# A change to a kernel

A Trainium2 kernel in raw Bass. Each change is traced through the code before it is run; then its result is given, and at the end why.

## The inputs

From the reference program:

~~~python
D_MODEL = 1024
BATCH = 1
SEQ = 256
DEPTH = 2
GRID_W = 64
CTX_LEN = 256
HEAD_DIM = 64
N_HEADS_TOTAL = D_MODEL // HEAD_DIM
A_HEADS = N_HEADS_TOTAL // 2
A_KV_HEADS = A_HEADS // 4
A_REP = A_HEADS // A_KV_HEADS
B_HEADS = N_HEADS_TOTAL // 4
C_HEADS = N_HEADS_TOTAL // 4
DIFF_DIM = HEAD_DIM // 2
WIN_H_MAX = 8
WIN_W = 16
Q_BLOCK = 128
FFN_DIM = ((8 * D_MODEL // 3 + 127) // 128) * 128
ROPE_THETA = 10000.0
EPS = 1e-6
IN_SIZES = (A_HEADS * HEAD_DIM, A_KV_HEADS * HEAD_DIM, A_KV_HEADS * HEAD_DIM,
            B_HEADS * HEAD_DIM, B_HEADS * HEAD_DIM, B_HEADS * HEAD_DIM,
            C_HEADS * HEAD_DIM, C_HEADS * HEAD_DIM, C_HEADS * HEAD_DIM)
IN_COLS = A_HEADS * HEAD_DIM + 2 * A_KV_HEADS * HEAD_DIM + 3 * B_HEADS * HEAD_DIM + 3 * C_HEADS * HEAD_DIM
N_META = 16
BLOCK = 128
N_PAD = BLOCK - N_META
FOX_HEADS = 8
FOX_HEAD_DIM = D_MODEL // 16
FOX_WIDTH = FOX_HEADS * FOX_HEAD_DIM
GLA_HEADS = 4
GLA_WIDTH = D_MODEL // 2
GLA_DK = GLA_DV // 2
def setup_inputs(seed=0):
    out = dict(first_inputs(seed))
    for name, value in second_inputs(seed + 1).items():
        if name != "x":
            out[name + "_2"] = value
    return out
def setup_inputs(seed=0):
    import zlib
    import numpy as np
    out = dict(_drawn_inputs(seed))
    spreads = {}
    factors = {'g_norm1': 8.0,
     'gq_a': 8.0,
     'gk_a': 8.0,
     'gq_b': 8.0,
     'gk_b': 8.0,
     'rpb_b': 8.0,
     'gq_c': 8.0,
     'gk_c': 8.0,
     'lambda_q1': 6.446,
     'lambda_k1': 5.477,
     'lambda_q2': 5.983,
     'lambda_k2': 3.208,
     'g_subln': 22.815,
     'g_norm2': 5.505,
     'conv_b': 5.971,
     'g_gla_out_2': 95.966,
     'g_post_ffn1_2': 24.032,
     'g_pre_ffn2_2': 22.549,
     'g_post_ffn2_2': 45.577,
     'w_alpha_up_2': 4.149,
     'b_alpha_2': 8.0,
     'b_f_2': 64.0,
     'g_pre_ffn1_2': 8.0,
     'g_pre_mix_2': 8.0,
     'g_post_mix_2': 26.657}
    for name, (base, spread) in spreads.items():
        noise = np.random.default_rng([zlib.crc32(name.encode()), seed]).standard_normal(out[name].shape)
        drawn = base * np.exp(spread * noise) if base else spread * noise
        out[name] = __import__('jax').numpy.asarray(drawn.astype(out[name].dtype))
    for name, factor in factors.items():
        out[name] = (out[name] * factor).astype(out[name].dtype)
    return out
~~~

## The kernel

This version passes the check below. Parts that the changes do not touch are left out, as marked.

~~~python
import math
from contextlib import ExitStack
import numpy as np
import concourse.bass as bass
from concourse import mybir
F32 = mybir.dt.float32
F32R = mybir.dt.float32r
I32 = mybir.dt.int32
ALU = mybir.AluOpType
ACT = mybir.ActivationFunctionType
AX = mybir.AxisListType
P = 128
D = 1024
KT = D // P
FT = 22
TX = 256
TC = 256
T1 = TX + TC
NMETA = 16
T2 = NMETA + TX
# ... lines 21 to 23 left out
CH = KT * P
ADA_RING = 8
AHEAD = 3
GROUP = 3
# ... lines 28 to 62 left out
class Step:
    def __init__(self, i, k, unroll):
        self.i, self.k, self.unroll, self.j = i, k, unroll, i * unroll + k
    def over(self, base, d):
        return self.i * (self.unroll // d) + (base + self.k) // d
def steps(eng, n, unroll, peel=0, tail=0):
    turns = n // unroll
    if turns - peel < 2:
        peel = turns
# ... lines 72 to 85 left out
        self.name, self.source, self.n, self.tiles, self.n0, self.g0 = name, source, n, tiles, n0, g0
def plan():
# ... lines 88 to 97 left out
    stages, n0, g0 = {}, 0, 0
    for name, source, n, tiles in spec:
        stages[name] = Stage(name, source, n, tiles, n0, g0)
        n0 += n
        g0 += tiles
# ... lines 103 to 110 left out
def build_program(nc, io):
# ... lines 112 to 114 left out
    with ctx:
        top = [0]
        def sb(name, shape, dtype=F32, at=None):
            size = 4 * int(np.prod(shape[1:]))
            size = -(-size // 32) * 32
            if at is None:
                at = top[0]
                top[0] += size
            return nc.alloc_sbuf_tensor_at(name, [P] + list(shape[1:]), dtype, offset=base + at)
        slab_bytes = 212832
        slab = ctx.enter_context(nc.sbuf_tensor("slab", [P, slab_bytes // 4], F32))
# ... lines 126 to 133 stand in the diff
        ident = sb("ident", [P, P])
        ones = sb("ones", [P, P])
        cols = sb("cols", [P, n_rows])
        eps_col = sb("eps_col", [P, 1])
# ... lines 138 to 140 left out
        lam = sb("lam", [P, 2, 8])
        ada_sel = sb("ada_sel", [P, 2])
        silu_c = sb("silu_c", [P, KT, 2])
        hmax = sb("hmax", [P, 2, 2])
# ... lines 145 to 152 stand in the diff
        first_top = top[0]
        top[0] = ffn_top
        nsq0 = sb("nsq0", [P, KT, T2])
        nrstd0 = sb("nrstd0", [P, 3, T2])
        assert top[0] <= first_top
        top[0] = arena
# ... lines 159 to 163 left out
        top[0] = arena
        c_turn = sb("c_turn", [P, 2, 4, P])
        top[0] = arena + 4 * T1 * (FT - 2)
        products_a = sb("products_a", [P, 2, 512])
        top[0] = arena + 4 * T1 * (2 * FT - 4)
        weights_a = sb("weights_a", [P, 2, CH])
        assert top[0] == ffn_top
        weights_b = nc.alloc_sbuf_tensor_at("weights_b", [P, 2, CH], F32, offset=base + h_at)
        products_b = nc.alloc_sbuf_tensor_at("products_b", [P, 2, 512], F32, offset=base + h_at + 8 * CH)
        top[0] = arena
        rows_in = sb("rows_in", [P, n_rows // P, P])
        top[0] = arena
        qkL = nc.alloc_sbuf_tensor_at("qkL", [P, 13, T1], F32R, offset=base + top[0])
# ... lines 177 to 212 left out
        silu2 = sb("silu2", [P, 2, T2])
        act32b = sb("act32b", [P, 2, T2])
# ... lines 215 to 263 left out
        ps = ctx.enter_context(nc.psum_tensor("ps", [P, 8, BANK], F32))
        def sem(name):
            return ctx.enter_context(nc.semaphore(name))
# ... lines 267 to 269 left out
        weights_loaded = [sem(f"weights_loaded{slot}") for slot in range(2)]
# ... lines 271 to 281 left out
        bank_free = [sem(f"bank_free{b}") for b in range(4)]
# ... lines 283 to 296 left out
        lam_prod = sem("lam_prod")
        lam_sum = sem("lam_sum")
        lam_exp = sem("lam_exp")
        mod_ready = sem("mod_ready")
        sq_ready = sem("sq_ready")
# ... lines 302 to 307 stand in the diff
        last_pair = sem("last_pair")
        t_ready = sem("t_ready")
        hh_ready = sem("hh_ready")
        h_ready = sem("h_ready")
        x_ready = sem("x_ready")
# ... lines 313 to 333 left out
        pair_l = sem("pair_l")
# ... lines 335 to 412 left out
        before = None
# ... lines 414 to 422 left out
        order = sorted(norms.values(), key=lambda n: n.idx)
        split_before, post_before = {}, {}
# ... lines 425 to 465 left out
        PAIRS = (6, 7, 0, 1, 2, 3, 4, 5)
# ... lines 467 to 491 left out
        def head_tiles(l):
            tq = T1 if l == 0 else TX
# ... lines 494 to 514 left out
        S = stages
        pair0 = {"up0": 0, "up1": FT, "up1_0": 2 * FT, "up2_0": 3 * FT, "up1_1": 4 * FT, "up2_1": 5 * FT}
# ... lines 517 to 526 left out
        def _(sp):
# ... lines 528 to 536 left out
            for st in stages.values():
                w = io[st.source[0]][st.source[1]]
                first = st.source[2] if len(st.source) > 2 else 0
                down = st.name.startswith("down")
                for s in steps(sp, st.n, 12 if down else RING):
                    if st.n0 == 0 and s.j < EARLY:
                        continue
                    slot = (st.n0 + s.k) % RING
                    sp.wait_ge(l_split, st.n0 + s.j + 1)
                    if down:
                        part = s.k % 3
                        size = DOWN_PARTS[part] * P
                        src = w[bass.ds(s.over(0, 3), 1), :, part * CH:part * CH + size].rearrange("o p c -> (o p) c")
                    else:
                        size = CH
                        src = w[bass.ds(s.j + first, 1)].rearrange("o p c -> (o p) c")
                    sp.dma_start(raw[:, slot, 0:size], src).then_inc(raw_loaded[slot], 16)
# ... lines 554 to 559 left out
        def _(pool):
            pool.dma_start(ident[:], io["ident"]).then_inc(tables_loaded, 16)
            for half in range(2):
                ks = slice(KT // 2 * half, KT // 2 * (half + 1))
                for dst, name in ((xT[:, ks, X0:T1], "xT"), (xT[:, ks, 0:TC], "ctxT")):
                    pool.dma_start(dst, io[name].rearrange("(k p) t -> p k t", p=P)[:, ks]).then_inc(x_loaded[half], 16)
            for l in range(2):
                def swap_keys():
                    pool.wait_ge(qk_low, N_HEADT * l + 1)
                    for dst, src in ((swapH, qkH), (swapL, qkL)):
                        pool.dma_start(dst[0:64, :], src[64:128, 8, :]).then_inc(swap_ready, 16)
                        pool.dma_start(dst[64:128, :], src[0:64, 8, :]).then_inc(swap_ready, 16)
# ... lines 572 to 580 left out
                else:
                    pool.wait_ge(h_ready, 8 * (2 * l + 1))
# ... lines 583 to 603 left out
                if l == 0:
# ... lines 605 to 607 left out
                    for j in range(2, NADA):
                        weights = weights_a if j < SUM_EARLY else weights_b
                        if j == SUM_EARLY:
                            up = stages["up0"]
                            pool.wait_ge(chunk_used, RING + up.n0 + up.n)
                        pool.wait_ge(c_summed, 2 * (j - 1))
                        pool.dma_start(weights[:, j % 2, :], io["w_ada"][1, j]).then_inc(weights_loaded[j % 2], 16)
            pool.wait_ge(h_ready, 24)
            pool.dma_start(xT[:, :, X2:X0], io["metaT"].rearrange("(k p) t -> p k t", p=P)).then_inc(meta_loaded, 16)
            for l in range(2):
                pool.wait_ge(y_ready, y_tiles[f"down1_{l}"] + 8)
                for dst, name in ((mask[:, T2 - P:T2], "causal"), (lmask[:], "lmask"), (wal[32:48], "wal%d" % l)):
                    src = io["w_alpha"][l].rearrange("r (t c) -> r t c", c=P) if name.startswith("wal") else io[name]
                    pool.dma_start(dst, src).then_inc(mix_tables, 16)
# ... lines 622 to 628 left out
                pool.memset(mask[:, 0:T2 - P], 0.0).then_inc(pool_set, 1)
        @block.tensor
        def _(pe):
            def product(out, a_h, a_l, b_h, b_l, start, stop):
# ... lines 633 to 641 stand in the diff
                    pe.wait_ge(bank_free[bank], (st.g0 + c) // 4 + 1)
                for k in ks:
# ... lines 644 to 657 stand in the diff
                    slot, bank = (st.n0 + s.k) % RING, (st.g0 + s.k) % 4
                    pe.wait_ge(l_split, RING + st.n0 + s.j + 1)
                    pe.wait_ge(bank_free[bank], s.over(st.g0, 4) + 1)
                    first = latest if latest and isinstance(s.j, int) and s.j == 0 else {}
                    order = [k for k in range(KT) if k not in first] + sorted(first)
# ... lines 663 to 670 stand in the diff
                    if after:
                        after(s)
            def token_major(st, tiles, hook):
                for i, (j, w) in enumerate(groups(st)):
                    slot, banks = (st.n0 + j) % RING, [(st.g0 + j + i) % 4 for i in range(w)]
                    pe.wait_ge(l_split, RING + st.n0 + j + w)
                    for b, bank in enumerate(banks):
                        pe.wait_ge(bank_free[bank], (st.g0 + j + b) // 4 + 1)
                    for t, t0 in enumerate(tiles):
                        out = ps[:, banks[t // 2 if w == 2 else 0], (t % (4 // w)) * w * P:(t % (4 // w) + 1) * w * P]
                        for k in range(KT):
                            b_h, b_l = wh[:, slot:slot + w, k * P:(k + 1) * P], wl[:, slot:slot + w, k * P:(k + 1) * P]
                            last = product(out, hH[:, k, t0:t0 + P], hL[:, k, t0:t0 + P], b_h, b_l, k == 0, k == KT - 1)
# ... lines 684 to 697 left out
            def widen(s):
# ... lines 699 to 704 left out
                    last.then_inc(c_turned, 1)
            def fold_sums():
                pe.wait_ge(fold_ready, 1)
                pe.wait_ge(c_summed, 2 * NADA)
# ... lines 709 to 715 stand in the diff
                    if part == 0:
                        pe.wait_ge(bank_free[bank], s.i + (st.g0 + s.k // 3) // 4 + 1)
                    for k in range(DOWN_PARTS[part]):
# ... lines 719 to 726 stand in the diff
                pe.matmul(ps[:, 5, 0:n.T], ones[:], n.nrstd[:, 0, 0:n.T], start=True, stop=False)
                pe.wait_ge(sq_ready, 8 * n.idx + 8)
                pe.matmul(ps[:, 5, 0:n.T], ones[:], n.nsq[:, 1, 0:n.T], start=False, stop=True).then_inc(ss_ready, 1)
            def late_norm(n):
# ... lines 731 to 734 left out
            def pair_attention(l):
                def scores(st):
# ... lines 737 to 744 left out
                    if st.bias:
                        for c in range(2):
                            last = pe.matmul(ps[:, b + c, 0:TX], ident[:], st.bias[c], start=False, stop=True,
# ... lines 748 to 758 left out
                def values(st):
# ... lines 760 to 765 left out
                    if st.first and st.idx >= 4:
                        pe.wait_ge(pair_l, 6 * l + st.idx - 3)
# ... lines 768 to 775 left out
                n, tq = len(run), T1 if l == 0 else TX
# ... lines 777 to 808 left out
            for l in range(2):
                tq = T1 if l == 0 else TX
# ... lines 811 to 813 left out
                else:
                    pe.wait_ge(silu_c_ready, 1)
                    for j in range(ADA_FIRST):
                        g, slot = j // 4, j % ADA_RING
                        if j % 4 == 0 and g >= 2:
                            pe.wait_ge(ada_row_ready, g - 1)
                        pe.wait_ge(ada_loaded[slot], 16 * (j // ADA_RING + 1))
# ... lines 821 to 852 left out
                def rotated(i):
# ... lines 854 to 858 left out
                    pe.matmul(ps[:, rot_bank(l, i), 0:TX], blocks[:, 2, :], qk[:, tiles[i][0], 0:TX], start=True, stop=True).then_inc(rot_ready, 1)
# ... lines 860 to 875 left out
                for i in range(GROUP, N_HEADT):
                    st, s, bank, (_, _, _, _, T) = head_chunk(l, i)
                    slot = (st.n0 + s.j) % RING
                    pe.wait_ge(l_split, RING + st.n0 + s.j + 1)
                    pe.wait_ge(bank_free[bank], (st.g0 + s.j) // 4 + 1)
                    for k in range(KT):
                        last = product(ps[:, bank, 0:T], *tile_w(slot, k), hH[:, k, 0:T], hL[:, k, 0:T], k == 0, k == KT - 1)
# ... lines 883 to 896 left out
                    pe.wait_ge(*after_tile(S[f"v{l}"], t))
                pe.wait_ge(qk_low, N_HEADT * (l + 1))
                pe.wait_ge(swap_ready, 64 * (l + 1))
                pe.wait_ge(bias_ready, l + 1)
# ... lines 901 to 912 stand in the diff
                st, n = S[f"mix_{l}"], norms["pre_mix", l]
                def dense(ci):
                    kind, di = ORDER[ci]
                    slot = (st.n0 + ci) % RING
                    pe.wait_ge(l_split, RING + st.n0 + ci + 1)
                    if kind != "dense":
                        out_tiles(kind, di, slot)
                        return
                    bank = di if di < 4 else di % 2
                    if di < 4:
                        pe.wait_ge(bank_free[bank], (st.g0 + di) // 4 + 1)
# ... lines 924 to 926 left out
                    for k in range(KT):
                        last = product(ps[:, bank, lo:T2], *tile_w(slot, k), hH[:, k, lo:T2], hL[:, k, lo:T2], k == 0, k == KT - 1)
                        if ci == GROUP and k == 5:
                            late_norm(n)
                    last.then_inc(chunk_used, 1)
                def out_tiles(kind, j, slot):
                    high, low = (foxHL[:, 0:4], foxHL[:, 4:8]) if kind == "fox" else (glaH[:], glaL[:])
# ... lines 934 to 991 left out
                def pairwise(lhs, rhs):
                    for h in range(4):
                        p0, t = (h % 2) * 64, h // 2
# ... lines 995 to 999 left out
                def meta_pairs(lhs, rhs, at):
                    for h in range(4):
                        p0, t = (h % 2) * 64, h // 2
# ... lines 1003 to 1006 left out
                def cross():
                    pe.wait_ge(xlev_ready, 8 * l + 1)
                    pe.wait_ge(lev_read, 8 * l + 1)
                    for h in range(4):
                        p0, t = (h % 2) * 64, h // 2
# ... lines 1012 to 1080 left out
                        if lev < 4 and l == 0:
                            meta_pairs(x, x, lev)
                        pairwise(x, x)
            for l in range(2):
# ... lines 1085 to 1092 stand in the diff
                mix(l)
                lo = late_lo(l)
                pe.wait_ge(mix_evicted, MIX_DENSE * (l + 1))
                pe.wait_ge(out_evicted, 16 * l + 14)
                feature_major(S[f"out_{l}"], T2, (actH2, actL2), peel=1, lo=lo,
                              latest={k: ((merge_h, 8 * l + k + 1), (merge_l, 8 * l + k + 1)) for k in range(KT)})
# ... lines 1099 to 1101 left out
        def _(act):
            links = [0]
            def link(ins):
                links[0] += 1
                ins.then_inc(act_chain, 1)
                act.wait_ge(act_chain, links[0])
            def split(st, s, ahead=AHEAD):
                base = st.n0 + ahead
                if isinstance(s.j, int) and base + s.j >= n_chunks:
                    return
                slot = (base + s.k) % RING
                act.wait_ge(raw_loaded[slot], s.over(base, RING) * 16 + 16)
                act.wait_ge(chunk_used, base + s.j + 1)
                act.activation(wh[:, slot, :], raw[:, slot, :], ACT.Copy).then_inc(h_split, 1)
# ... lines 1116 to 1121 left out
            def modulated(n):
                base = 8 * split_before[n.idx]
                for k in range(KT):
                    act.wait_ge(t_ready, base + k + 1)
# ... lines 1126 to 1128 left out
                    ins.then_inc(hh_ready, 1)
            def root(n):
                act.wait_ge(ss_ready, n.idx + 1)
                act.activation(n.rstd, ps[:, 5, n.lo:n.T], ACT.Ln, bias=eps_col[:]).then_inc(ln_ready, 1)
                act.wait_ge(ln_ready, n.idx + 1)
                act.activation(n.rstd, n.rstd, ACT.Exp, scale=-0.5).then_inc(root_ready, 1)
            def gained(n, k):
                act.activation(hH[:, k, n.lo:T2], xs(k, n.lo), ACT.Copy, scale=col(n.which, n.layer, k)).then_inc(hh_ready, 1)
# ... lines 1137 to 1154 left out
            def pair_attention(l):
                tq = T1 if l == 0 else TX
# ... lines 1157 to 1163 left out
                def round_pair(st):
                    act.wait_ge(pair_pv, st.g + 1)
                    act.activation(hH[:, st.p, 0:tq], ps[:, st.bank, 0:tq], ACT.Copy).then_inc(pair_h, 1)
                def squares(st):
# ... lines 1168 to 1171 left out
                    act.activation(csq, ps[:, st.bank, 0:tq], ACT.Square).then_inc(diff_sq, 1)
# ... lines 1173 to 1175 left out
                for i in range(n + 7):
                    if 3 <= i < n + 3:
                        copy_even(run[i - 3])
                    if 7 <= i < n + 7 and run[i - 7].last and run[i - 7].diff:
                        st = run[i - 7]
                        act.wait_ge(diff_ms, 2 * l + st.idx + 1)
                        act.activation(crs, ps[:, st.bank, 0:tq], ACT.Ln, bias=eps_col[:]).then_inc(diff_ln, 1)
# ... lines 1183 to 1193 left out
                    if 8 <= i and i - 8 < n and run[i - 8].last and run[i - 8].diff:
                        st = run[i - 8]
                        act.wait_ge(diff_n, 2 * l + st.idx + 1)
                        act.activation(hH[:, st.p, 0:tq], csum[:, 0:tq], ACT.Copy).then_inc(diff_h, 1)
            def silus(st, p0, lo):
                def round_act(s, back, j):
                    act.wait_ge(act32_ready, p0 + j + 1)
                    act.activation(actH2[:, bass.ds(j, 1), lo:].rearrange("p a t -> p (a t)"), act32b[:, back % 2, lo:],
                                   ACT.Copy).then_inc(actH_ready, 1)
                for s in steps(act, st.n, RING, peel=1):
                    bank = (st.g0 + s.k) % 4
                    if not presplit(st, s, st):
# ... lines 1206 to 1212 stand in the diff
                round_act(None, FT - 1, FT - 1)
            def values_to_sbuf(st, dst, tiles, after):
                for which, (j, w) in enumerate(groups(st)):
                    for i in range(w):
                        split(st, Step(0, j + i, RING))
                    act.wait_ge(chunk_used, RING + st.n0 + j + w)
                    for i in range(w):
                        bank, t0, tn = (st.g0 + j + i) % 4, i * 2, min(4 // w, tiles - i * 2)
                        act.activation(dst[:, t0:t0 + tn, j * P:(j + w) * P],
                                       ps[:, bank, 0:tn * w * P].rearrange("p (t c) -> p t c", c=w * P),
                                       ACT.Copy).then_inc(bank_free[bank], 1)
                    after(which)
# ... lines 1225 to 1342 left out
            for l in range(2):
# ... lines 1344 to 1355 left out
                tq = T1 if l == 0 else TX
# ... lines 1357 to 1382 left out
                for i in range(N_HEADT):
# ... lines 1384 to 1388 left out
                    if i == 2:
                        act.activation(qk[:, t, 0:T], ps[:, bank, 0:T], ACT.Copy).then_inc(bank_free[bank], 1)
# ... lines 1391 to 1420 left out
                p0 = pair0[f"up{l}"]
# ... lines 1422 to 1425 left out
                for s in steps(act, st.n, RING, peel=1):
                    bank, r, part = (st.g0 + s.k) % 4, (s.k // 2) % 2, s.k % 2
                    pair = s.over(0, 2)
# ... lines 1429 to 1458 left out
            for l in range(2):
                def ffn(which):
                    up, dn = f"up{which}_{l}", f"down{which}_{l}"
# ... lines 1462 to 1465 left out
                    for s in steps(act, st.n, 12, peel=2 * (st.n0 + st.n == n_chunks)):
                        split(st, s)
                        if s.k % 3 == 2:
# ... lines 1469 to 1473 left out
                            act.activation(y2[:, tile, lo:].rearrange("p a t -> p (a t)"), ps[:, bank, lo:T2], ACT.Copy,
                                           scale=gains2[:, l, 2 * which - 2, tile]).then_inc(bank_free[bank], 1)
# ... lines 1476 to 1486 left out
                for s in steps(act, st.n, RING):
# ... lines 1488 to 1491 left out
                    act.activation(one(y2)(s), ps[:, bank, lo:T2], ACT.Copy,
                                   scale=gains2[:, l, 1, bass.ds(s.j, 1)]).then_inc(bank_free[bank], 1)
# ... lines 1494 to 1502 left out
        def _(dve):
            links = [0]
            def link(ins):
                links[0] += 1
                ins.then_inc(dve_chain, 1)
                dve.wait_ge(dve_chain, links[0])
            def split(st, s, ahead=AHEAD):
                base = st.n0 + ahead
                if isinstance(s.j, int) and base + s.j >= n_chunks:
                    return
                slot = (base + s.k) % RING
                dve.wait_ge(h_split, base + s.j + 1)
# ... lines 1515 to 1522 left out
            def add_square(n):
# ... lines 1524 to 1529 left out
                ins = dve.tensor_tensor(n.nrstd[:, 0, n.lo:T], n.nsq[:, 0, n.lo:T] if k == 1 else n.nrstd[:, 0, n.lo:T],
# ... lines 1531 to 1537 left out
            def transition(p, n=None, st=None):
                g0 = 8 * post_before[p.idx]
                dve.wait_ge(root_ready, p.idx + 1)
                def scaled(k):
                    dve.tensor_tensor(p.nh32[:, k, p.lo:], y2[:, k, p.lo:], p.rstd, ALU.mult).then_inc(post_t, 1)
                def added(k):
                    dve.wait_ge(post_t, g0 + k + 1)
                    dve.tensor_tensor(xs(k, p.lo), p.nh32[:, k, p.lo:], xs(k, p.lo), ALU.add).then_inc(x_tile, 1)
# ... lines 1546 to 1554 left out
                dve.wait_ge(x_tile, g0 + KT)
# ... lines 1556 to 1563 left out
            def last_norm(p):
                dve.wait_ge(root_ready, p.idx + 1)
                rstd = p.rstd.unsqueeze(1).to_broadcast([P, 2, TX])
                def scaled(q):
                    t = slice(2 * q, 2 * q + 2)
                    dve.tensor_tensor(p.nh32[:, t, p.lo:], y2[:, t, p.lo:], rstd, ALU.mult).then_inc(last_scaled, 1)
                scaled(0)
                for q in range(4):
# ... lines 1572 to 1575 left out
                    dve.tensor_tensor(xT[:, t, X0:T1], p.nh32[:, t, p.lo:], xT[:, t, X0:T1], ALU.add).then_inc(last_pair, 1)
            def rest(n, k):
                dve.wait_ge(hh_ready, 8 * split_before[n.idx] + k + 1)
                dve.scalar_tensor_tensor(hL[:, k, n.lo:T2], xs(k, n.lo), col(n.which, n.layer, k), hH[:, k, n.lo:T2].bitcast(F32), ALU.mult,
                                         ALU.subtract).then_inc(h_ready, 1)
            def scaled(n, k):
                for t0, tn, c, x0, r0 in segments(n):
                    ins = dve.scalar_tensor_tensor(n.nh32[:, k, t0:t0 + tn], xT[:, k, x0:x0 + tn],
# ... lines 1584 to 1586 left out
            def shifted(n, k):
                base = 8 * split_before[n.idx]
                dve.wait_ge(t_ready, base + k + 1)
                dve.wait_ge(hh_ready, base + k + 1)
                for t0, tn, c, _, _ in segments(n):
                    ins = dve.scalar_tensor_tensor(hL[:, k, t0:t0 + tn], n.nh32[:, k, t0:t0 + tn],
                                                   mod[:, (24 if n.which else 0) + k, c:c + 1],
                                                   hH[:, k, t0:t0 + tn].bitcast(F32), ALU.add, ALU.subtract)
                ins.then_inc(h_ready, 1)
# ... lines 1596 to 1604 left out
            def sum_chunk(c, loads, slot, vectors, weights, products):
                dve.wait_ge(weights_loaded[slot], 16 * loads)
                for v in vectors:
                    if not (isinstance(c, int) and c == 0 and v == 0):
                        dve.wait_ge(c_summed, 2 * c + v)
                    for g in range(2):
                        last = dve.scalar_tensor_tensor(products[:, g, :], weights[:, slot, 512 * g:512 * g + 512], 1.0,
                                                        c_wide[:, v, :], ALU.mult, ALU.mult, accum_out=c_sums[:, g, bass.ds(2 * c + v, 1)])
                    last.then_inc(c_summed, 1)
            def add_gated(st, l, gate, T, unroll, then, between=None):
                per = unroll // 4 if unroll == 12 else 1
                for s in steps(dve, st.n, unroll, peel=2):
# ... lines 1617 to 1621 left out
                    t = s.over(0, 3) if per == 3 else s.j
                    bank = (st.g0 + (s.k // 3 if per == 3 else s.k)) % 4
                    wait_tile(st, s)
                    segs = ((0, TX, 0, X0), (TX, TC, 1, 0)) if T == T1 else ((0, TX, 0, X0),)
                    for t0, tn, c, x0 in segs:
# ... lines 1627 to 1632 stand in the diff
                dve.sem_inc(x_ready, 8)
            def largest(st):
                dve.wait_ge(pair_s, st.g + 1)
                dve.tensor_reduce(hmax[:, st.g % 2, :], ps[:, st.scores:st.scores + 2, 0:st.nk], AX.X, ALU.max,
                                  negate=True).then_inc(pair_max, 1)
            def pair_attention(l):
                tq = T1 if l == 0 else TX
                crs = rtmp[:, 1].rearrange("p a t -> p (a t)")[:, 0:tq]
                run = pair_steps(l)
                n = len(run)
                for i in range(n + 7):
                    if 9 <= i and i - 9 < n and run[i - 9].last and run[i - 9].diff:
                        st = run[i - 9]
                        dve.wait_ge(diff_h, 2 * l + st.idx + 1)
                        dve.tensor_tensor(hL[:, st.p, 0:tq], csum[:, 0:tq], hH[:, st.p, 0:tq].bitcast(F32),
# ... lines 1648 to 1660 left out
                    if 5 <= i < n + 5 and run[i - 5].last and not run[i - 5].diff:
                        st = run[i - 5]
                        dve.wait_ge(pair_h, 6 * l + st.idx - 1)
                        dve.tensor_tensor(hL[:, st.p, 0:tq], ps[:, st.bank, 0:tq], hH[:, st.p, 0:tq].bitcast(F32),
                                          ALU.subtract).then_inc(pair_l, 1)
# ... lines 1666 to 1670 left out
            def mix(l):
# ... lines 1672 to 1674 left out
                def halves(v, c0, n, b):
# ... lines 1676 to 1694 left out
                def decays(lev):
                    b = 1 << lev
                    dve.wait_ge(xlev_ready, 8 * l + lev + 1)
                    for c0, n in spans(lev):
                        lo, up = halves(cb[:], c0, n, b)
                        dlo, dup = halves(dec[:, 0], c0, n, b)
                        mid = lo[:, :, :, b - 1:b].to_broadcast([P, 2, n // (2 * b), b])
# ... lines 1702 to 1731 left out
                def edges():
# ... lines 1733 to 1737 left out
                    dve.tensor_tensor(dec[:, 1, :, 0:P], ends[1].to_broadcast([P, 2, P]), cb[:, :, 144:272],
                                      ALU.add).then_inc(dec_in, 1)
# ... lines 1740 to 1753 left out
                def evict_out(pos, kind, j):
                    for o in range(2):
# ... lines 1756 to 1770 left out
                        dve.tensor_tensor(y2[:, t, late:], y2[:, t, late:], gates[:, 8 + t, late:], ALU.add).then_inc(merge_y, 1)
# ... lines 1772 to 1776 left out
                def evict(pos):
# ... lines 1778 to 1784 left out
                    src, scale = ps[:, bank, lo:T2], 1.0
# ... lines 1786 to 1801 left out
                    dve.scalar_tensor_tensor(dst, src, scale, rstd_mix[:, lo:], ALU.mult, ALU.mult).then_inc(mix_evicted, 1)
# ... lines 1803 to 1899 left out
            for l in range(2):
# ... lines 1901 to 1922 left out
                def first_modulation(g):
                    dve.wait_ge(ada_turned, g + 1)
                    pair, r, gain = slice(2 * g, 2 * g + 2), row["b_ada", 0], row["g_norm1", 0] + 2 * g
# ... lines 1926 to 1963 left out
                def head_roped(i):
                    t, which = tiles[i][0], tiles[i][3]
# ... lines 1966 to 1971 left out
                    dve.tensor_tensor(qk[:, t, 0:TX], rtmp[:, b, 0], rtmp[:, b, 1], ALU.add).then_inc(roped, 1)
# ... lines 1973 to 2015 left out
                if l == 0:
# ... lines 2017 to 2021 left out
                    dve.tensor_reduce(fold[:], ident[:].rearrange("p (s f) -> p f s", s=2), AX.X, ALU.add).then_inc(fold_ready, 1)
                tq = T1 if l == 0 else TX
# ... lines 2024 to 2040 left out
                p0 = pair0[f"up{l}"]
                segs = tq // TX
                def rest_act(back, j):
                    dve.wait_ge(actH_ready, p0 + j + 1)
                    one = (slice(None), bass.ds(j, 1), slice(0, tq))
                    dve.tensor_tensor(actL[one].rearrange("p a t -> p (a t)"), act32[:, back % 2, 0:tq],
                                      actH[one].rearrange("p a t -> p (a t)").bitcast(F32), ALU.subtract).then_inc(actL_ready, 1)
                for s in steps(dve, st.n, RING, peel=1, tail=1 - l):
                    bank, r, part = (st.g0 + s.k) % 4, (s.k // 2) % 2, s.k % 2
                    pair = s.over(0, 2)
# ... lines 2051 to 2056 left out
                    dve.scalar_tensor_tensor(y[:, :, 1:TX], v[:, :, 0:TX - 1], cols[:, bass.ds(pair + w0, 1)],
                                             y[:, :, 1:TX], ALU.mult, ALU.add).then_inc(conv_tap, 1)
                    dve.wait_ge(conv_tap, g + 1)
                    ins = dve.scalar_tensor_tensor(y[:, :, 0:TX - 1], v[:, :, 1:TX], cols[:, bass.ds(pair + w0 + 88, 1)],
                                                   y[:, :, 0:TX - 1], ALU.mult, ALU.add)
                    ins.then_inc(bank_free[bank], 1)
# ... lines 2063 to 2067 left out
                    if part == 1:
# ... lines 2069 to 2074 left out
                        dve.wait_ge(silu_ready, p0 + pair + 1)
# ... lines 2076 to 2078 left out
                add_gated(S[f"down{l}"], l, 40, tq, 12, then=last_rest if l else in_down, between=None if l else sum_in_down)
# ... lines 2080 to 2086 left out
            link(last)
            dve.wait_ge(root_ready, norms["pre_ffn1", 0].idx + 1)
            for l in range(2):
                def ffn(which):
                    st = S[f"up{which}_{l}"]
                    p0 = pair0[st.name]
                    rstd, lo = norms[f"pre_ffn{which}", l].rstd, norms[f"pre_ffn{which}", l].lo
                    def rest_act(back, j):
                        dve.wait_ge(actH_ready, p0 + j + 1)
                        one = (slice(None), bass.ds(j, 1), slice(lo, T2))
                        dve.tensor_tensor(actL2[one].rearrange("p a t -> p (a t)"), act32b[:, back % 2, lo:],
                                          actH2[one].rearrange("p a t -> p (a t)").bitcast(F32),
                                          ALU.subtract).then_inc(actL_ready, 1)
                    for s in steps(dve, st.n, RING, peel=1):
                        if not presplit(st, s, st):
                            split(st, s)
# ... lines 2103 to 2119 stand in the diff
                    for s in steps(dve, 24, 12, peel=2):
                        if s.j == 23:
                            add_square(norms[f"post_ffn{which}", l])
                        split(S[f"down{which}_{l}"], s)
                        if s.k % 3 == 2 and 8 <= s.j < 23:
                            add_square(norms[f"post_ffn{which}", l])
# ... lines 2126 to 2128 left out
                for s in steps(dve, 8, RING, peel=2):
# ... lines 2130 to 2173 left out
def laid_out(a):
# ... lines 2175 to 2201 left out
    both = lambda w: np.stack([packed(w[l]) for l in range(2)])
# ... lines 2203 to 2218 left out
    for which in (1, 2):
# ... lines 2220 to 2222 left out
def kernel(**inputs):
# ... lines 2224 to 2228 left out
    for name, a in {**laid_out(given), **constant_tables()}.items():
        a = np.ascontiguousarray(a)
        arrays[f"in_{name}"] = a
        io[name] = nc.dram_tensor(f"in_{name}", a.shape, mybir.dt.from_np(a.dtype), kind="ExternalInput").ap()
    io["out"] = nc.dram_tensor("out_x", (D, TX), F32, kind="ExternalOutput").ap()
# ... lines 2234 to 2236 left out
~~~

## The check

Each version is built for the chip and then run in the instruction-level simulator with its race detector on. The run must end, and the outputs must be finite and agree with the reference within bounds. A version can fail by a data race, a semaphore race, a deadlock, NaN or inf, wrong values, a read of memory that it has not written, or a refusal by the build. The simulator fills memory that was never written with NaN and refuses most reads of bytes that still belong to an earlier tile. The race detector takes semaphore waits and drains, with what follows from them, as order. Queue order serves between TensorE's matmuls and transposes, except in the row-tile case below; on another engine it does not order a compute instruction's write after an earlier compute instruction's read, whatever the distance. It also counts as data races, when nothing orders them, two engines on one PSUM bank and 32-partition quadrant, reads included; two matmuls from different row tiles of one tiling mode into one bank and quadrant; and two Pool instructions in which different Q7 cores both read or both write the same 16 partitions, the cores being counted from each operand's start partition. A wait on an engine's compute instruction covers its earlier compute instructions. Most reads of SBUF or PSUM bytes last written under another tensor's name are refused, padding included.

## Change 1, to the kernel above

~~~diff
--- before.py
+++ after.py
@@ -126,8 +126,8 @@
         base = nc.sbuf_base - slab_bytes if nc.sbuf_base >= slab_bytes else 0
         xT = sb("xT", [P, KT, T1])
         h_at = top[0]
-        hH = sb("hH", [P, KT, T1], F32R)
-        hL = sb("hL", [P, KT, T1], F32R)
+        hHL = sb("hHL", [P, 2, KT, T1], F32R)
+        hH, hL = hHL[:, 0], hHL[:, 1]
         raw = sb("raw", [P, RING, CH])
         wh = sb("wh", [P, RING, CH], F32R)
         wl = sb("wl", [P, RING, CH], F32R)
@@ -145,8 +145,8 @@
         hsum = sb("hsum", [P, 4, 2])
         hinv = sb("hinv", [P, 4, 2])
         arena = top[0]
-        actH = sb("actH", [P, FT, T1], F32R)
-        actL = sb("actL", [P, FT, T1], F32R)
+        actHL = sb("actHL", [P, 2, FT, T1], F32R)
+        actH, actL = actHL[:, 0], actHL[:, 1]
         ffn_top = top[0]
         conv = sb("conv", [P, 2, 2, T1])
         act32 = sb("act32", [P, 2, T1])
@@ -302,6 +302,8 @@
         sq_added = sem("sq_added")
         ss_ready = sem("ss_ready")
         sum_ready = sem("sum_ready")
+        gate_scaled = sem("gate_scaled")
+        value_scaled = sem("value_scaled")
         root_ready = sem("root_ready")
         x_tile = sem("x_tile")
         last_scaled = sem("last_scaled")
@@ -633,9 +635,16 @@
                 pe.matmul(out, a_h, b_h, start=start, stop=False)
                 pe.matmul(out, a_h, b_l, start=False, stop=False)
                 return pe.matmul(out, a_l, b_h, start=False, stop=stop)
+            def product_wide(bank, a_h, a_l, both, high, start, stop):
+                if start:
+                    pe.matmul(ps[:, bank, :], a_h, both, start=True, stop=False)
+                last = pe.matmul(ps[:, bank, 0:TX], a_l, high, start=False, stop=False)
+                if not start:
+                    last = pe.matmul(ps[:, bank, :], a_h, both, start=False, stop=stop)
+                return last
             def tile_w(slot, t):
                 return wh[:, slot, t * P:(t + 1) * P], wl[:, slot, t * P:(t + 1) * P]
-            def first_group(st, high, low, base, src=(hH, hL), lo=0, T=T2, ks=range(KT)):
+            def first_group(st, high, low, base, src=(hH, hL), lo=0, T=T2, ks=range(KT), wide=False):
                 tiles = [((st.n0 + c) % RING, (st.g0 + c) % 4) for c in range(GROUP)]
                 for c, (slot, bank) in enumerate(tiles):
                     pe.wait_ge(l_split, RING + st.n0 + c + 1)
@@ -644,14 +653,16 @@
                     pe.wait_ge(high, base + k + 1)
                     for slot, bank in tiles:
                         w_h, w_l = tile_w(slot, k)
-                        pe.matmul(ps[:, bank, lo:T], w_h, src[0][:, k, lo:T], start=k == 0, stop=False)
-                        pe.matmul(ps[:, bank, lo:T], w_l, src[0][:, k, lo:T], start=False, stop=False)
+                        out = ps[:, bank, 0:TX] if wide else ps[:, bank, lo:T]
+                        pe.matmul(out, w_h, src[0][:, k, lo:T], start=k == 0, stop=False)
+                        pe.matmul(out, w_l, src[0][:, k, lo:T], start=False, stop=False)
                     pe.wait_ge(low, base + k + 1)
                     for slot, bank in tiles:
-                        last = pe.matmul(ps[:, bank, lo:T], tile_w(slot, k)[0], src[1][:, k, lo:T], start=False, stop=k == KT - 1)
+                        out = ps[:, bank, TX:2 * TX] if wide else ps[:, bank, lo:T]
+                        last = pe.matmul(out, tile_w(slot, k)[0], src[1][:, k, lo:T], start=False, stop=k == KT - 1)
                         if k == KT - 1:
                             last.then_inc(chunk_used, 1)
-            def feature_major(st, T, src=(hH, hL), peel=0, after=None, skip=0, mid=None, lo=0, latest=None):
+            def feature_major(st, T, src=(hH, hL), peel=0, after=None, skip=0, mid=None, lo=0, latest=None, wide=False):
                 for s in steps(pe, st.n, RING, peel=max(peel, skip > 0)):
                     if isinstance(s.j, int) and s.j < skip:
                         continue
@@ -663,8 +674,12 @@
                     for k in order:
                         for ready, count in first.get(k, ()):
                             pe.wait_ge(ready, count)
-                        last = product(ps[:, bank, lo:T], *tile_w(slot, k), src[0][:, k, lo:T], src[1][:, k, lo:T],
-                                       k == order[0], k == order[-1])
+                        if wide:
+                            last = product_wide(bank, *tile_w(slot, k), hHL[:, :, k, lo:T], src[0][:, k, lo:T],
+                                                k == order[0], k == order[-1])
+                        else:
+                            last = product(ps[:, bank, lo:T], *tile_w(slot, k), src[0][:, k, lo:T], src[1][:, k, lo:T],
+                                           k == order[0], k == order[-1])
                         if mid and isinstance(s.j, int) and s.j == skip and k == 5:
                             late_norm(mid)
                     last.then_inc(chunk_used, 1)
@@ -709,7 +724,7 @@
                 for g in range(2):
                     last = pe.matmul(ps[64 * g:64 * g + 64, 7, 0:2 * NADA], fold[:], c_sums[:, g, :], start=True, stop=True)
                 last.then_inc(ada_turned, 1)
-            def down(st, T, src, p0, lo=0):
+            def down(st, T, src, p0, lo=0, wide=False):
                 for s in steps(pe, st.n, 12):
                     slot, bank, part = (st.n0 + s.k) % RING, (st.g0 + s.k // 3) % 4, s.k % 3
                     pe.wait_ge(l_split, RING + st.n0 + s.j + 1)
@@ -719,8 +734,12 @@
                         kk = 8 * part + k
                         if s.k < 3 and (kk == 0 or kk >= FT - 2):
                             pe.wait_ge(actL_ready, p0 + (FT - 2 if kk == 0 else kk + 1))
-                        last = product(ps[:, bank, lo:T], *tile_w(slot, k), src[0][:, kk, lo:T], src[1][:, kk, lo:T],
-                                       kk == 0, kk == FT - 1)
+                        if wide:
+                            last = product_wide(bank, *tile_w(slot, k), actHL[:, :, kk, lo:T], src[0][:, kk, lo:T],
+                                                kk == 0, kk == FT - 1)
+                        else:
+                            last = product(ps[:, bank, lo:T], *tile_w(slot, k), src[0][:, kk, lo:T], src[1][:, kk, lo:T],
+                                           kk == 0, kk == FT - 1)
                     last.then_inc(chunk_used, 1)
             def norm(n):
                 pe.wait_ge(sq_added, (KT - 2) * (n.idx + 1))
@@ -901,12 +920,12 @@
                 next(attention, None)
                 pe.wait_ge(pair_l, 6 * l + 5)
                 pe.wait_ge(diff_l, 2 * (l + 1))
-                feature_major(S[f"out{l}"], tq, peel=1, after=None if l else widen, latest={PAIRS[-1]: ((pair_l, 6 * (l + 1)),)})
+                feature_major(S[f"out{l}"], tq, peel=1, wide=l == 1, after=None if l else widen, latest={PAIRS[-1]: ((pair_l, 6 * (l + 1)),)})
                 n = norms["n2", l]
                 norm(n)
                 first_group(S[f"up{l}"], hh_ready, h_ready, 8 * split_before[n.idx], T=tq)
                 feature_major(S[f"up{l}"], tq, skip=GROUP)
-                down(S[f"down{l}"], tq, (actH, actL), pair0[f"up{l}"])
+                down(S[f"down{l}"], tq, (actH, actL), pair0[f"up{l}"], wide=l == 1)
                 if l == 0:
                     fold_sums()
             def mix(l):
@@ -1085,8 +1104,9 @@
                 def ffn(which):
                     n = norms[f"pre_ffn{which}", l]
                     up, dn = f"up{which}_{l}", f"down{which}_{l}"
-                    first_group(S[up], hh_ready, h_ready, 8 * split_before[n.idx], lo=n.lo)
-                    feature_major(S[up], T2, skip=GROUP, mid=n, lo=n.lo)
+                    wide = which == 2 and l == 1
+                    first_group(S[up], hh_ready, h_ready, 8 * split_before[n.idx], lo=n.lo, wide=wide)
+                    feature_major(S[up], T2, skip=GROUP, mid=n, lo=n.lo, wide=wide)
                     down(S[dn], T2, (actH2, actL2), pair0[up], lo=n.lo)
                     late_norm(norms[f"post_ffn{which}", l])
                 ffn(1)
@@ -1206,7 +1226,10 @@
                         split(st, s)
                     pair = s.over(0, 2)
                     if s.k % 2 == 0:
-                        act.wait_ge(bank_free[bank], s.over(st.g0, 4) + 2)
+                        if st.name == "up2_1":
+                            act.wait_ge(gate_scaled, pair + 1)
+                        else:
+                            act.wait_ge(bank_free[bank], s.over(st.g0, 4) + 2)
                         act.activation(silu2[:, (s.k // 2) % 2, lo:], silu2[:, (s.k // 2) % 2, lo:], ACT.Silu).then_inc(silu_ready, 1)
                     elif not (isinstance(pair, int) and pair == 0):
                         round_act(s, s.k // 2 + 1, pair - 1)
@@ -1627,6 +1650,9 @@
                         x = xT[:, bass.ds(t, 1), x0:x0 + tn].rearrange("p a t -> p (a t)")
                         g = mod[:, bass.ds(t + gate, 1), c:c + 1].rearrange("p a c -> p (a c)")
                         last = dve.scalar_tensor_tensor(x, ps[:, bank, t0:t0 + tn], g, x, ALU.mult, ALU.add)
+                    if l == 1:
+                        link(last)
+                        last = dve.scalar_tensor_tensor(x, ps[:, bank, TX:2 * TX], g, x, ALU.mult, ALU.add)
                     last.then_inc(bank_free[bank], 1)
                     then(t)
                 dve.drain()
@@ -2103,17 +2129,30 @@
                         pair = s.over(0, 2)
                         bank, r = (st.g0 + s.k) % 4, (s.k // 2) % 2
                         wait_tile(st, s)
+                        wide = which == 2 and l == 1
+                        halves = ps[:, bank, :].rearrange("p (h t) -> p t h", h=2)
                         if s.k % 2 == 0:
-                            dve.tensor_tensor(silu2[:, r, lo:], ps[:, bank, lo:T2], rstd,
-                                              ALU.mult).then_inc(bank_free[bank], 1)
+                            if wide:
+                                dve.tensor_reduce(silu2[:, r, lo:], halves, AX.X, ALU.add).then_inc(bank_free[bank], 1)
+                                dve.wait_ge(bank_free[bank], s.over(st.g0, 4) + 2)
+                                dve.tensor_tensor(silu2[:, r, lo:], silu2[:, r, lo:], rstd, ALU.mult).then_inc(gate_scaled, 1)
+                            else:
+                                dve.tensor_tensor(silu2[:, r, lo:], ps[:, bank, lo:T2], rstd,
+                                                  ALU.mult).then_inc(bank_free[bank], 1)
                             continue
                         if not (isinstance(pair, int) and pair < 2):
                             dve.wait_ge(actL_ready, p0 + pair - 1)
-                        dve.tensor_tensor(act32b[:, r, lo:], ps[:, bank, lo:T2], rstd,
-                                          ALU.mult).then_inc(bank_free[bank], 1)
+                        if wide:
+                            dve.tensor_reduce(act32b[:, r, lo:], halves, AX.X, ALU.add).then_inc(bank_free[bank], 1)
+                        else:
+                            dve.tensor_tensor(act32b[:, r, lo:], ps[:, bank, lo:T2], rstd,
+                                              ALU.mult).then_inc(bank_free[bank], 1)
                         if not (isinstance(pair, int) and pair == 0):
                             rest_act(s.k // 2 + 1, pair - 1)
                         dve.wait_ge(bank_free[bank], s.over(st.g0, 4) + 2)
+                        if wide:
+                            dve.tensor_tensor(act32b[:, r, lo:], act32b[:, r, lo:], rstd, ALU.mult).then_inc(value_scaled, 1)
+                            dve.wait_ge(value_scaled, pair + 1)
                         dve.wait_ge(silu_ready, p0 + pair + 1)
                         dve.tensor_tensor(act32b[:, r, lo:], act32b[:, r, lo:], silu2[:, r, lo:], ALU.mult).then_inc(act32_ready, 1)
                     rest_act(FT - 1, FT - 1)
~~~

### Trace

1. Hunks in order.
- hH/hL become halves of one hHL [P,2,KT,T1]; actH/actL become halves of actHL [P,2,FT,T1].
- New semaphores gate_scaled and value_scaled.
- PE: product_wide, plus a wide option in first_group and feature_major. Columns 0:256 of a bank take w_h·x_h + w_l·x_h, and columns 256:512 take w_h·x_l.
- PE: down gains the wide option. out1, down1 and up2_1 use it.
- ACT silus: for up2_1 the gate waits on gate_scaled instead of bank_free.
- DVE add_gated: a second accumulate for l == 1.
- DVE ffn: tensor_reduce over the two halves, then a multiply by rstd in place.

2. Layout. hH was 8·512·4 = 16384 bytes per partition, a multiple of 32, so hL followed it with no gap. hHL is 32768 bytes with the halves at the same offsets. actH was 22·2048 = 45056 bytes = 32·1408, so ffn_top is unchanged. `assert top[0] == ffn_top` uses 4·T1·(2·FT−4) plus 8192, the same total. weights_b and products_b take 8192 + 4096 bytes from h_at, inside the old hH. No address moves. Two names merge into one, so no read gains a foreign writer. hH is now an access pattern, and uses such as `hH[:, k, ...].bitcast(F32)` slice again. The kernel already slices a slice: `foxHL[:, 0:4]` becomes `high`. Dynamic indexing of a pattern also occurs in `w[bass.ds(...)]`.

3. Is the wide matmul legal? `hHL[:, :, k, lo:T]` is 2 runs. For out1, lo=0 and T=TX, giving 2·256 = 512 columns, one bank and the Trainium skill's limit for a moving operand (its TensorE page). The 3-D moving operand against a 2-D output matches token_major's `wh[:, slot:slot+w, ...]`. For up2_1, T2−lo must be 256, so n.lo must be 16. The definition of lo is left out, but only the X tokens are needed after the last mixing layer, and last_norm adds `p.nh32[:, t, p.lo:]` to `xT[:, t, X0:T1]`, which is 256 wide, so the closing layer's lo is 16. pre_ffn2 of that layer feeds the same columns; its own line is left out.

4. Flags in product_wide. k == order[0]: the full bank with start=True, then a_l·high into 0:256 with start=False, which accumulates on set bits. Middle k: a_l·high, then the full bank, both adding. Last k: the full bank with stop. The sum is a_h·b_h + a_l·b_h in the lower half and a_h·b_l in the upper, the three terms of `product`. In down, start comes at kk=0 in part 0 and stop at kk=21 in part 2; parts 1 and 2 begin with start False. Correct.

5. Flags in first_group wide. Does the upper half, which never has start=True, pick up stale data? At k=0 the w_h matmul into 0:256 has start=True, and the Trainium skill's PSUM page says this clears the bits of the whole 2 KiB bank on the quadrants written. The w_h·src[1] matmul then finds the bits clear at 256:512 and overwrites. k=1..7 add. No second start occurs in that bank before k=7. The lower half never has stop=True, but the bank's last matmul, the upper half's at k=7, has it, and the same page says last_mm has no observable effect on hardware. Closed.

6. Readiness of the low half. out1 now reads both halves at once per k. Before it stand `pair_l >= 6*l+5` and `diff_l >= 2*(l+1)`; tile 5 is taken last after `pair_l >= 12`. hL is written after hH in each tile (`pair_h` before the subtract), so both halves are ready. In down1, kk=0 waits actL_ready p0+20, covering tiles 0..19; kk=20 and 21 wait p0+21 and p0+22. rest_act waits actH_ready, so the high half follows. In up2_1, first_group ends with both h counts at base+8 before chunk 3 reads hHL.

7. add_gated, l == 1. out1 has n=8 and unroll RING. RING must divide 44 and be a multiple of 4 for static banks, so it is 4: 2 turns, peel 2, all unrolled. down1: 24/12 = 2 turns, all unrolled. The Python counter in `link` is therefore exact in each copy. T = TX gives one segment, so x and g are tile t's. First: x += g·ps[0:256], `link(last)` waits for its completion. Second: x += g·ps[256:512], then bank_free once. Each instruction has one then_inc. The link closes the read-after-write on x. A follower that waits on bank_free sees the later write. The body of `then` is left out, but the increment it could wait on still sits on the final write.

8. bank_free counts. PE waits over+1 and the evictor's increment brings over+2. In wide, each bank still gets one increment per tile, on the reduce or on the second accumulate. The columns now written at 256:512 are guarded by the same bank wait, and both readers finish before or with that increment.

9. Gate chain of up2_1, 44 chunks, 11 turns, peel 1. Chunk 0, pair 0, r=0: reduce writes silu2[0], waits bank_free over+2 (its own increment), multiplies in place, gate_scaled=1. ACT waits gate_scaled 1, runs Silu, silu_ready p0+1. Chunk 2: gate_scaled=2. Middle i=5, k=2: pair=11, gate_scaled=12, and ACT waits 12. Last: pair 21, count 22. The semaphore is used only there, starting at 0, and one engine increments it. A later increment cannot stand in for an earlier one, as they come from one queue in order.

10. Reuse of silu2[r]. Could the reduce of pair p write while the product of pair p−2 reads it? In pair p−1, rest_act waits actH_ready p0+p−1, which follows ACT's wait on act32_ready p0+p−1, which the product of p−2 raised. DVE has then observed that completion. Does ACT's dropped bank_free wait leave anything open? gate_scaled comes later than the reduce, so it implies the same and more. Closed.

11. Value chain. Chunk 1: reduce writes act32b[0], bank_free; the wait over+2 sees it; multiply by rstd, value_scaled=1, wait 1; wait silu_ready p0+1; product. Pair 2 reuses slot 0: `actL_ready >= p0+1` shows rest_act 0 done and, through it, ACT's read. Middle pair 11 waits value_scaled 12; last pair waits 22. rest_act between reduce and multiply touches the other slot. The three writes to act32b[r] are each separated by a wait.

12. Is the reduce correct? `halves` is [P,256,2] with h innermost; AX.X add yields [P,256], matching silu2[:, r, lo:] for lo=16. One PSUM input, fp32 output in SBUF: legal. The name `halves` is local here, separate from the one inside mix.

13. Deadlock around the late norm: DVE may need rstd before chunk 3. PE runs late_norm in chunk 3 at k=5, whose bank differs from those of chunks 0..2, so it does not wait on their release. Unchanged by wide. Two more semaphores are small growth; the total cannot be formed.

14. Weighing. No fault is met. The riskiest new access is the second accumulate into x in add_gated, closed by `link(last)`; next is the upper half in first_group, closed by the whole-bank clearing at k=0. What remains open is the left-out value of n.lo for pre_ffn2 and whether strided reads across both halves are tracked exactly. The forecast is a pass.

Verdict before the run: it passes the check (chance of passing: 84 in 100).

### Result

The version passed the check. It also gave the right result on a Trainium2 chip.

## Why change 1 passed

A near version read memory that it had not written, or went out of bounds:

~~~text
RuntimeError: Attempt to read data for sbuf tensor hHL_52 (id: 10) accessed memory that's potentially conflicting with
  - hH_50 (line 123, 
~~~

From that version to this one:

~~~diff
--- before.py
+++ after.py
@@ -127,7 +127,6 @@
         xT = sb("xT", [P, KT, T1])
         h_at = top[0]
-        hH = sb("hH", [P, KT, T1], F32R)
-        hL = sb("hL", [P, KT, T1], F32R)
-        hHL = nc.alloc_sbuf_tensor_at("hHL", [P, 2, KT, T1], F32R, offset=base + h_at)
+        hHL = sb("hHL", [P, 2, KT, T1], F32R)
+        hH, hL = hHL[:, 0], hHL[:, 1]
         raw = sb("raw", [P, RING, CH])
         wh = sb("wh", [P, RING, CH], F32R)
@@ -147,7 +146,6 @@
         hinv = sb("hinv", [P, 4, 2])
         arena = top[0]
-        actH = sb("actH", [P, FT, T1], F32R)
-        actL = sb("actL", [P, FT, T1], F32R)
-        actHL = nc.alloc_sbuf_tensor_at("actHL", [P, 2, FT, T1], F32R, offset=base + arena)
+        actHL = sb("actHL", [P, 2, FT, T1], F32R)
+        actH, actL = actHL[:, 0], actHL[:, 1]
         ffn_top = top[0]
         conv = sb("conv", [P, 2, 2, T1])
@@ -658,9 +656,9 @@
                         out = ps[:, bank, 0:TX] if wide else ps[:, bank, lo:T]
                         pe.matmul(out, w_h, src[0][:, k, lo:T], start=k == 0, stop=False)
-                        pe.matmul(out, w_l, src[0][:, k, lo:T], start=False, stop=wide and k == KT - 1)
+                        pe.matmul(out, w_l, src[0][:, k, lo:T], start=False, stop=False)
                     pe.wait_ge(low, base + k + 1)
                     for slot, bank in tiles:
                         out = ps[:, bank, TX:2 * TX] if wide else ps[:, bank, lo:T]
-                        last = pe.matmul(out, tile_w(slot, k)[0], src[1][:, k, lo:T], start=wide and k == 0, stop=k == KT - 1)
+                        last = pe.matmul(out, tile_w(slot, k)[0], src[1][:, k, lo:T], start=False, stop=k == KT - 1)
                         if k == KT - 1:
                             last.then_inc(chunk_used, 1)
~~~

The change makes one instruction read both halves of a split operand, so the bytes must be written under the name that is read. The printed line `hH, hL = hHL[:, 0], hHL[:, 1]` makes the halves views of the one tensor `hHL`, and `actH, actL = actHL[:, 0], actHL[:, 1]` does the same for the other pair. Writes such as the activation into `hH[:, k, ...]` are therefore writes of `hHL`, which `product_wide` reads as `both`.

The near version kept `hH` and `hL` as tensors of their own and laid `hHL` over them with `alloc_sbuf_tensor_at`. The addresses were the same, but the read was refused: the message names a read of `hHL_52` conflicting with `hH_50`. The check's rule, that most reads of bytes last written under another tensor's name are refused, decides the case.

The other delicate place is the upper half in `first_group`. Its first matmul has `start=False`; the lower half's `start=k == 0` came before it in the same bank. The Trainium skill's PSUM page says such a matmul clears the bits of the whole 2 KiB bank on the quadrants written, so the upper half overwrites, then adds. The near version's flags differed there too, but its message does not concern them; their effect alone was not run.

The trace in hindsight. The forecast was right. Step 2 decided it: two names merge into one, so no foreign writer remains. Step 5 closed the flags. Step 7 does not prove "RING must divide 44": `steps` is partly left out and the function has a `tail`, and 44 itself would also satisfy both of its conditions. The value 4 does follow from printed lines, though `RING` is not printed. The `% 4` bank numbers call for a multiple of 4, the slots in the loops unrolled by 12 call for a divisor of 12, and with `RING` at 12 the tensors `xT`, `hHL`, `raw`, `wh`, `wl` and `actHL` alone would need 286720 bytes, more than the slab's 212832. The turn count of step 9 and the positions it picks therefore stand. Step 3 rested on the left-out `n.lo` of the last `pre_ffn2`. The run settles that doubt: `halves` has 256 columns and must match `silu2[:, r, lo:]`, so `lo` is 16. It also settles step 14's doubt over reads across both halves.

To carry over. When a change makes one instruction read across two buffers that used to be separate tensors, check that the writers reach those bytes through views of the same tensor, not through an alias at the same address. When it splits one bank into two column ranges whose accumulations are open at once, check that only the first matmul there has `start=True`.
